# A change to a kernel

A Trainium2 kernel in raw Bass. Each change is traced through the code before it is run; then its result is given, and at the end why.

## The inputs

From the reference program:

~~~python
D_MODEL = 1024
BATCH = 1
SEQ = 256
DEPTH = 2
GLA_HEADS = 4
GLA_VW = D_MODEL // 2
GLA_DV = GLA_VW // GLA_HEADS
GLA_KW = GLA_VW // 2
GLA_DK = GLA_KW // GLA_HEADS
GLA_LORA = 16
GLA_TAU = 16.0
GLA_CHUNK = 64
RWKV_W = D_MODEL - GLA_VW
RWKV_HEAD = 64
RWKV_HEADS = RWKV_W // RWKV_HEAD
RWKV_W_LORA = 32
RWKV_A_LORA = 32
RWKV_G_LORA = 96
RWKV_LNX_EPS = 64e-5
ATT_HEADS = 8
ATT_HEAD = D_MODEL // ATT_HEADS
IDX_HEADS = 8
IDX_DIM = 64
TOPK_MAX = 256
Q_BLOCK = 128
ROPE_THETA = 10000.0
NEG = -1e30
PEER_HEADS = 8
PEER_DKEY = 128
PEER_NKEYS = 128
PEER_N_EXPERTS = PEER_NKEYS * PEER_NKEYS
PEER_TOPK = 16
PEER_TOKEN_BLOCK = 128
DN_ALPHA = (2 * DEPTH) ** 0.25
DN_BETA = (8 * DEPTH) ** -0.25
LN_EPS = 1e-5
N_EVEN = (DEPTH + 1) // 2
N_ODD = DEPTH // 2
GLA_SPLITS = (GLA_KW, GLA_KW, GLA_VW, GLA_VW, GLA_LORA)
RWKV_SPLITS = (RWKV_W, RWKV_W, RWKV_W, RWKV_W_LORA, RWKV_A_LORA, RWKV_G_LORA)
GLA_IN = sum(GLA_SPLITS)
RWKV_IN = sum(RWKV_SPLITS)
F32 = jnp.float32
def setup_inputs(seed=0):
    out = dict(first_inputs(seed))
    for name, value in second_inputs(seed + 1).items():
        if name != "x":
            out[name + "_2"] = value
    return out
def setup_inputs(seed=0):
    import zlib
    import numpy as np
    out = dict(_drawn_inputs(seed))
    spreads = {}
    factors = {'gla_a_b': 3.246,
     'rwkv_w2': 8.0,
     'rwkv_lnx_b': 2.705,
     'norm_mix_g_2': 3.392,
     'conv_b_2': 11.827,
     'conv_ln_g_2': 18.013,
     'conv_ln_b_2': 16.28,
     'hgrn_onorm_g_2': 8.0,
     'norm_xa_g_2': 8.0,
     'norm_mem_g_2': 7.655,
     'router_group_b_2': 64.0,
     'router_expert_b_2': 43.904,
     'final_norm_g_2': 7.858,
     'norm_ffn_g_2': 8.0,
     'router_group_w_2': 3.857,
     'router_expert_w_2': 3.713,
     'moe_w_gate_2': 3.492,
     'moe_w_up_2': 3.306,
     'moe_w_down_2': 3.3}
    for name, (base, spread) in spreads.items():
        noise = np.random.default_rng([zlib.crc32(name.encode()), seed]).standard_normal(out[name].shape)
        drawn = base * np.exp(spread * noise) if base else spread * noise
        out[name] = jnp.asarray(drawn.astype(out[name].dtype))
    for name, factor in factors.items():
        out[name] = (out[name] * factor).astype(out[name].dtype)
    return out
~~~

## The kernel

This version passes the check below. Parts that the changes do not touch are left out, as marked.

~~~python
from contextlib import ExitStack
import numpy as np
import concourse.bass as bass
from concourse import mybir
ALU = mybir.AluOpType
ACT = mybir.ActivationFunctionType
AXX = mybir.AxisListType.X
F32 = mybir.dt.float32
U32 = mybir.dt.uint32
I32 = mybir.dt.int32
F32R = mybir.dt.float32r
BF16 = mybir.dt.bfloat16
P = 128
T = 256
TT = T // P
D = 1024
KD = D // P
# ... lines 18 to 28 left out
NKEYS = 128
# ... lines 30 to 33 left out
NSLOT = 4
JC = 2
TG = 32
JG = 8
PEER_SLOTS = NKEYS // JC
# ... lines 39 to 73 left out
NCONST = _at
# ... lines 75 to 79 left out
SEQ = {}
_n = 0
for _i, _name in enumerate(FIX):
    SEQ[_name] = _n
# ... lines 84 to 115 left out
def two_blocks(nc, x, mem, consts, cols, rows, small, subk, wfix, peer, moe, gtab, ctab, kvtab, out):
# ... lines 117 to 119 left out
    xtok = nc.alloc_sbuf_tensor("xtok", [P, TT, D], F32)
    xT_at = -(-nc.sbuf_base // 32) * 32
    xT = nc.alloc_sbuf_tensor("xT", [P, KD, T], F32)
    xT_r = nc.alloc_sbuf_tensor_at("xT_rounded", [P, KD * T], F32R, offset=xT_at)
    con = nc.alloc_sbuf_tensor("con", [P, NCONST], F32)
# ... lines 125 to 134 left out
    ps = nc.alloc_psum_tensor("ps", [P, 8, 512], F32)
# ... lines 136 to 160 left out
    def bank(b, *shape):
        v = ps[:, b, :]
        n = 1
        for d in shape:
            n *= d
        v = v[:, 0:n] if shape else v
        if len(shape) == 2:
            return v.rearrange("p (a b) -> p a b", a=shape[0])
        if len(shape) == 3:
            return v.rearrange("p (a b c) -> p a b c", a=shape[0], b=shape[1])
        return v
# ... lines 172 to 180 left out
    def S(name):
        if name not in sems:
            sems[name] = nc.alloc_semaphore(name)
        return sems[name]
    full = [S(f"slot{s}_loaded") for s in range(NSLOT)]
# ... lines 186 to 207 left out
    def chunk_wait(pe, n):
        pe.wait_ge(full[n % NSLOT], 16 * (n // NSLOT + 1))
# ... lines 210 to 234 left out
        for tt in range(TT):
# ... lines 236 to 240 left out
    def take_transposed(dve, dst, use, gain=None):
        for tt in range(TT):
# ... lines 243 to 252 left out
    def pe_turn_tile(pe, src, use, tt):
        pe.wait_ge(S("z_ready"), TILE_Z[use] + tt + 1)
        for q in range(2):
            for k in range(4):
                c = (4 * q + k) * P
                last = pe.transpose(ps[:, 2 * tt + q, k * P:(k + 1) * P], src[:, tt, c:c + P], ident)
            last.then_inc(S("tile_turned"), 1)
    def pe_tile_taken(pe, use, tt):
        pe.wait_ge(S("tile_by_dve"), TILE_DVE[use] + tt + 1)
        pe.wait_ge(S("tile_by_act"), TILE_ACT[use] + tt + 1)
    def dve_take_tile(dve, use, tt):
        gain, bias = TILE_GAIN[use]
        if bias:
            dve.wait_ge(S("norm_cols_in"), 1)
        dve.wait_ge(S("tile_turned"), TILE_PE[use] + 2 * tt + 1)
        for k in range(4):
            dst, src = xT[:, k, tt * P:(tt + 1) * P], ps[:, 2 * tt, k * P:(k + 1) * P]
            if bias:
                last = dve.tensor_scalar(dst, src, col(gain, k), col(bias, k), ALU.mult, ALU.add)
            else:
                last = dve.tensor_scalar(dst, src, col(gain, k), None, ALU.mult)
        last.then_inc(S("tile_by_dve"), 1)
    def act_take_tile(act, use, tt):
        gain, bias = TILE_GAIN[use]
        if bias:
            act.wait_ge(S("norm_cols_in"), 1)
        act.wait_ge(S("tile_turned"), TILE_PE[use] + 2 * tt + 2)
        for k in range(4, 8):
            dst, src = xT[:, k, tt * P:(tt + 1) * P], ps[:, 2 * tt + 1, (k - 4) * P:(k - 3) * P]
            if bias:
                last = act.activation(dst, src, ACT.Identity, bias=col(bias, k), scale=col(gain, k))
            else:
                last = act.activation(dst, src, ACT.Copy, scale=col(gain, k))
        last.then_inc(S("tile_by_act"), 1)
# ... lines 287 to 303 left out
    def dve_rows_gained(dve, use, rows_in):
        dve.wait_ge(S("tile_turned"), TILE_PE[use] + 4)
        dve.wait_ge(S("lnrow_in"), rows_in)
        link(dve.tensor_tensor(xtok[:, :, :], xtok[:, :, :], over(lnrow[:, 0, :], 1, TT), ALU.mult))
        link(dve.tensor_tensor(xtok[:, :, :], xtok[:, :, :], over(lnrow[:, 1, :], 1, TT), ALU.add))
        dve.sem_inc(S("x_ready"), 1)
    def pe_channels(pe, w, c0, n, rhs, b, o, kd=KD):
# ... lines 311 to 316 stand in the diff
                             start=(k == 0), stop=(k == kd - 1))
        return last
    def slot(name, cols_, kd=KD):
        return ring[:, SEQ[name] % NSLOT, 0:kd * cols_].rearrange("p (k n) -> p k n", k=kd)
# ... lines 321 to 394 left out
    catT = A(12048, KD, T)
# ... lines 396 to 406 stand in the diff
    def even_clear(pool):
# ... lines 408 to 416 left out
                       rows[0:1, o:o + 2 * D].to_broadcast([P, 2 * D])).then_inc(S("lnrow_in"), 16)
# ... lines 418 to 427 stand in the diff
        pe.transpose(ps[:, 7, 0:n], lnrow[0:n, 0, 0:P], ident[0:n, 0:n]).then_inc(S("norm_rows_turned"), 1)
# ... lines 429 to 437 left out
        def pair_of_tiles(name):
            chunk_wait(pe, SEQ[name])
            for h in range(2):
                b = turn()
                for i in range(2):
                    last = pe_channels(pe, slot(name, 512), (2 * h + i) * P, P, xT, b, i * T)
                last.then_inc(mm, 1)
        def two_token_tiles(name):
            chunk_wait(pe, SEQ[name])
            for tt in range(TT):
                pe_tokens(pe, slot(name, 512), 0, 512, xT, tt, turn()).then_inc(mm, 1)
        pair_of_tiles("gqk")
        chunk_wait(pe, SEQ["gsm"])
        w = slot("gsm", 176)
        b = turn()
        pe_channels(pe, w, 0, 16, xT, b, 0)
        pe_channels(pe, w, 16, 32, xT, b, T).then_inc(mm, 1)
        b = turn()
# ... lines 456 to 462 stand in the diff
        last.then_inc(S("gz_mm"), 1)
# ... lines 464 to 467 left out
        for tt in range(TT):
# ... lines 469 to 472 left out
        for h2 in range(2):
            for i in range(2):
                for tt in range(TT):
                    q = slice(64 * h2, 64 * h2 + 64)
# ... lines 477 to 490 left out
        for tt in range(TT):
# ... lines 492 to 514 left out
        for tt in range(TT):
# ... lines 516 to 519 left out
        for tt in range(TT):
# ... lines 521 to 533 left out
        for tt in range(TT):
# ... lines 535 to 649 left out
        for tt in range(TT):
# ... lines 651 to 685 left out
        for tt in range(TT):
            pe.wait_ge(S("cat_ready"), tt + 1)
            for k in range(4):
                last = pe.transpose(ps[:, tt, k * P:(k + 1) * P], cat[:, tt, 512 + k * P:512 + (k + 1) * P], ident)
# ... lines 690 to 695 stand in the diff
    def even_scalar(act):
# ... lines 697 to 744 left out
        for tt in range(TT):
# ... lines 746 to 797 left out
        for tt in range(TT):
            act.wait_ge(S("tile_turned"), tt + 1)
            act.copy(catT[:, 0:4, tt * P:(tt + 1) * P], bank(6 + tt, 4, P)).then_inc(S("tile_by_act"), 1)
        for tt in range(TT):
            std_on_scalar(act, f"lnx.{tt}", lst[:, 1, 8 * tt:8 * tt + 8])
            act.wait_ge(S("tile_turned"), 3 + tt)
# ... lines 804 to 815 stand in the diff
# ... lines 816 to 818 left out
        for i in range(2):
            for c in range(NC64):
                q = slice(c * C64, (c + 1) * C64)
# ... lines 822 to 869 left out
        for tt in range(TT):
# ... lines 871 to 1044 left out
        for tt in range(TT):
# ... lines 1046 to 1061 left out
        for tt in range(TT):
            dve.wait_ge(S("eo_mm"), tt + 1)
            for h in range(2):
                xs = xtok[:, tt, 512 * h:512 * h + 512]
                last = dve.scalar_tensor_tensor(xs, xs, ALPHA, bank(4 + 2 * h + tt), ALU.mult, ALU.add)
# ... lines 1067 to 1073 stand in the diff
    cand = A(4096, TT, 8, 256)
    qTp = A(8192, 8, T)
# ... lines 1076 to 1101 left out
    def memory_turned(pe):
        pe.wait_ge(S("mem_normed"), 1)
        pe.wait_ge(S("h_gelu"), PEER_SLOTS)
        for tt in range(TT):
# ... lines 1106 to 1110 left out
    def memory_group(pe, g):
        name, h = ("xk0", "xk1", "xv0", "xv1")[g // 2], g % 2
        b = 5 if g == 7 else 4 + g % 4
        if h == 0:
            chunk_wait(pe, SEQ[name])
# ... lines 1116 to 1124 left out
        for tt in range(TT):
# ... lines 1126 to 1146 left out
        for tt in range(TT):
# ... lines 1148 to 1153 left out
        for tt in range(TT):
            last = dve.tensor_scalar(memtok[:, tt, :], memtok[:, tt, :], rsm_m[:, tt:tt + 1], None, ALU.mult)
        last.then_inc(S("mem_normed"), 1)
    def load_memory(pool):
        pool.wait_ge(S("h_mm"), JC * PEER_SLOTS)
        pool.dma_start(memtok, mem.rearrange("(a p) d -> p a d", p=P)).then_inc(S("mem_in"), 16)
    lnst2, lnst5 = A(23680, TT, 16), A(23648, TT, 16)
    xn1 = A(0, TT, D)
    GROUPS = T // 8
    SHARE = TG // 8
    BLOCK = JG // JC
    NB = 4
# ... lines 1166 to 1186 left out
    def u_raw(c, j):
# ... lines 1188 to 1206 stand in the diff
            for c in range(2):
                q = slice(64 * c, 64 * c + 64)
                for h4 in range(2):
                    for h in range(4):
                        last = pe.matmul(ps[:, 4 * tt + 2 * c + h4, h * P:(h + 1) * P],
                                         qTp[q, 4 * h4 + h, tt * P:(tt + 1) * P], skT[q, 4 * h4 + h, :],
                                         start=True, stop=True)
                    last.then_inc(S("psc_mm"), 1)
        hb, gb = PEER_SLOTS * l, GROUPS * l
        def experts_h(c):
            if c >= 2:
                pe.wait_ge(S("h_gelu"), hb + c - 1)
            for j in range(JC):
                m = JC * (hb + c) + j
                pe.wait_ge(S("w1_lo"), m + 1)
                for k in range(KD):
# ... lines 1223 to 1244 left out
        def tile_y(c, j, tt):
            m = JC * (hb + c) + j
            q = slice(tt * P, (tt + 1) * P)
            for h in range(2):
                d = slice(512 * h, 512 * h + 512)
                last = three_passes(pe, bank(4 + 2 * tt + h), (coef_hi[c % 2][:, j, q], coef_lo[c % 2][:, j, q]),
                                    (v_hi[m % NB][:, d], v_lo[m % NB][:, d]),
                                    c == 0 and j == 0, c == PEER_SLOTS - 1 and j == JC - 1)
            return last
        def experts_y(c):
            pe.wait_ge(S("coef"), hb + c + 1)
            for j in range(JC):
                m = JC * (hb + c) + j
                pe.wait_ge(S("w2_lo"), m + 1)
                for tt in range(TT):
# ... lines 1260 to 1271 stand in the diff
        for c in range(PEER_SLOTS):
            experts_h(c)
            if c == SLOTS_AT:
                turn_slots()
# ... lines 1276 to 1282 stand in the diff
        last_experts_y()
    def peer_scalar(act, l):
        hb, gb = PEER_SLOTS * l, GROUPS * l
        def round_x():
            act.wait_ge(S("tile_by_dve"), TILE_DVE[f"xtp{l}"] + 2)
            act.wait_ge(S("tile_by_act"), TILE_ACT[f"xtp{l}"] + 2)
            act.copy(xT_hi, xT[:, :, :]).then_inc(S("x_hi"), 1)
# ... lines 1290 to 1296 stand in the diff
            act.copy(s_sb[:, tt, 8 * c + 4 * h4:8 * c + 4 * h4 + 4, :], bank(b, 4, P)).then_inc(S("psc_ev"), 1)
        def split_u(c, j):
            m = JC * (hb + c) + j
            if j == 0:
                act.wait_ge(*u_loaded(l, c))
            if c >= 2:
                act.wait_ge(S("h_mm"), m - NB + 1)
            act.copy(u_hi[m % NB], u_raw(c, j)).then_inc(S("w1_hi"), 1)
        def gelu(c):
            q = c // BLOCK
            act.wait_ge(S("h_mm"), JC * (hb + c + 1))
            if c % BLOCK == 0 and q >= 2:
                act.wait_ge(h_stored[q % 2], 16 * (8 * l + q // 2))
            at = c % BLOCK * JC
            act.activation(h_out[q % 2][:, at:at + JC, :], bank(c % 2, JC, T), ACT.Gelu).then_inc(S("h_gelu"), 1)
            if c % BLOCK == BLOCK - 1:
                act.wait_ge(S("h_gelu"), hb + c + 1)
# ... lines 1314 to 1326 left out
        def split_v(c, j):
            m = JC * (hb + c) + j
            if j == 0:
                act.wait_ge(*v_loaded(l, c))
# ... lines 1331 to 1344 stand in the diff
            for j in range(JC):
                split_u(c, j)
        for c in range(PEER_SLOTS):
            if c + 2 < PEER_SLOTS:
                split_u(c + 2, 0)
            if c == PEER_SLOTS - 1:
# ... lines 1351 to 1354 left out
            if c + 2 < PEER_SLOTS:
# ... lines 1356 to 1361 left out
        for c in range(1, PEER_SLOTS):
# ... lines 1363 to 1369 left out
        for tt in range(TT):
            std_on_scalar(act, f"lnf{l}.{tt}", lnst2[:, tt, 14:15])
            if l == 0:
# ... lines 1373 to 1378 stand in the diff
        def split_x():
            dve.wait_ge(S("x_hi"), l + 1)
            dve.wait_ge(S("tile_by_act"), TILE_ACT[f"xtp{l}"] + 2)
            if l == 1:
                dve.wait_ge(S("kv_stored"), 32)
            dve.tensor_tensor(xT_lo, xT[:, :, :], xT_hi.bitcast(F32), ALU.subtract).then_inc(S("x_split"), 1)
        def residue_u():
            nonlocal done
            for j in range(JC):
                m = JC * (hb + done) + j
                dve.wait_ge(S("w1_hi"), m + 1)
                dve.tensor_tensor(u_lo[m % NB], u_raw(done, j), u_hi[m % NB].bitcast(F32), ALU.subtract)\
# ... lines 1391 to 1415 left out
        for tt in range(TT):
# ... lines 1417 to 1422 left out
        for tt in range(TT):
# ... lines 1424 to 1490 left out
        def residue_v(c, j):
            m = JC * (hb + c) + j
            dve.wait_ge(S("w2_hi"), m + 1)
            dve.tensor_tensor(v_lo[m % NB], v_raw(c, j), v_hi[m % NB].bitcast(F32), ALU.subtract).then_inc(S("w2_lo"), 1)
        def residue_coef(c):
            at = c % BLOCK * JC
            dve.wait_ge(S("coef_hi"), hb + c + 1)
            dve.tensor_tensor(coef_lo[c % 2], h_in[c // BLOCK % 2][:, at:at + JC, :], coef_hi[c % 2].bitcast(F32),
                              ALU.subtract).then_inc(S("coef"), 1)
        for c in range(PEER_SLOTS):
# ... lines 1501 to 1508 left out
        for tt in range(TT):
            dve.wait_ge(S("y_tile"), TT * l + tt + 1)
            for h in range(2):
# ... lines 1512 to 1517 stand in the diff
                dve_take_tile(dve, "xto", tt)
            else:
                dve.wait_ge(S("lnrow_in"), 64)
                link(dve.tensor_tensor(xtok[:, tt, :], xtok[:, tt, :], lnrow[:, 0, :], ALU.mult))
                link(dve.tensor_tensor(xtok[:, tt, :], xtok[:, tt, :], lnrow[:, 1, :], ALU.add))
                link(dve_tile_rms(dve, f"n1.{tt}", xtok[:, tt, :], lnst5[:, tt, :], xn1[:, tt, :]))
                dve.sem_inc(S("z_ready"), 1)
# ... lines 1525 to 1530 stand in the diff
        def load_u(c):
            if c >= 4:
                sp.wait_ge(S("w1_lo"), JC * (hb + c - 3))
            elif c % 2 == 0:
                last = before_peer[l]
                name, count = used[at_seq[last - (last - (3, 0)[c // 2]) % NSLOT]]
                sp.wait_ge(S(name), count)
            sp.dma_start(half_slot(c % 4), peer[hb + c, :, 0:2048]).then_inc(half_full[c % 4], 16)
        def load_v(c):
            if c >= 8:
                sp.wait_ge(S("w2_lo"), JC * (hb + c - 7))
            elif c < 4:
                sp.wait_ge(S("w1_lo"), JC * (hb + PEER_SLOTS - 4 + c + 1))
            elif c < 6:
                for q in range(2):
                    sp.wait_ge(h_stored[q], 16 * (8 * l + 8))
            else:
                sp.wait_ge(S("h_mm"), JC * (hb + PEER_SLOTS))
            sp.dma_start(half_slot(c % 8), peer[hb + c, :, 2048:4096]).then_inc(half_full[c % 8], 16)
        def load_block(b):
            q = b % 2
            if b >= 2:
                sp.wait_ge(S("coef"), hb + BLOCK * (b - 1))
            else:
                for n in range(2):
                    sp.wait_ge(g_stored[n], 16 * (4 * l + 4))
            sp.wait_ge(h_stored[q], 16 * (8 * l + b // 2 + 1))
# ... lines 1558 to 1576 left out
        for tt in range(TT):
# ... lines 1578 to 1593 left out
    def odd_tensor(pe):
        def into(n, tt):
            name, w = (("oqi", 512), ("okv", 328), ("oq0", 512), ("oq1", 512))[n]
            chunk_wait(pe, SEQ[name])
# ... lines 1598 to 1610 left out
        for tt in range(TT):
# ... lines 1612 to 1621 left out
        for tt in range(TT):
# ... lines 1623 to 1639 left out
        def turn_weights(tt):
            pe.wait_ge(S("odd_vector"), ODD_DVE["op"] + 4 * tt)
            for st in range(tt + 1):
                for h in range(8):
                    last = pe.transpose(ps[:, 2 * st + h // 4, (h % 4) * P:(h % 4 + 1) * P],
                                        logit[:, h, st * P:(st + 1) * P], ident)
            last.then_inc(S("odd_tensor"), 1)
        def attend(tt):
            pe.wait_ge(S("odd_vector"), ODD_DVE["opt_ev"] + 4 * tt)
            for h4 in range(2):
                b = (2, 3)[h4] if tt == 0 else h4
                for st in range(tt + 1):
                    last = pe.matmul(ps[:, b, :], kv_raw[:, st, P:2 * P], pT[:, st, h4 * 512:(h4 + 1) * 512],
                                     start=(st == 0), stop=(st == tt))
            last.then_inc(S("odd_tensor"), 1)
# ... lines 1655 to 1660 stand in the diff
        logits(0)
# ... lines 1662 to 1674 left out
    def odd_scalar(act):
# ... lines 1676 to 1681 left out
        for tt in range(TT):
# ... lines 1683 to 1694 left out
        weights(1)
# ... lines 1696 to 1702 stand in the diff
            a = rotA[:, 0:2 * n * half].rearrange("p (h e) -> p h e", e=half)
# ... lines 1704 to 1713 left out
        for tt in range(TT):
# ... lines 1715 to 1726 left out
        for tt in range(TT):
# ... lines 1728 to 1751 left out
        for tt in range(TT):
# ... lines 1753 to 1766 left out
            for st in range(tt + 1):
                for h4 in range(2):
                    last = dve.tensor_copy(pT[:, st, h4 * 512:(h4 + 1) * 512], bank(2 * st + h4))
# ... lines 1770 to 1775 left out
        for tt in range(TT):
            dve.wait_ge(S("oo_tile"), tt + 1)
            for h in range(2):
                xs = xtok[:, tt, 512 * h:512 * h + 512]
                last = dve.scalar_tensor_tensor(xs, xs, ALPHA, bank(4 + 2 * h + tt), ALU.mult, ALU.add)
# ... lines 1781 to 1787 stand in the diff
    gc, gr = A(0, TT, D), A(2048, TT, D)
# ... lines 1789 to 1810 left out
    mT = A(8312, KD, T)
    IN2 = ["w2f", "w2q", "w2a", "w2g", "w2i", "w2gr", "w2gc0", "w2gc1", "w2gq0", "w2gq1"]
# ... lines 1813 to 1816 left out
    def load_second(pool):
        pool.wait_ge(S("cat_ready"), 1)
# ... lines 1819 to 1829 stand in the diff
            if g >= 4:
                pe.wait_ge(S("in2_ev"), g - 3)
            if name in ("w2f", "w2q", "w2a", "w2g"):
                for i in range(2):
                    last = pe_channels(pe, slot(name, 512), (2 * h + i) * P, P, xT, g % 4, i * T)
            else:
                last = pe_tokens(pe, slot(name, 512), 0, 512, xT, h, g % 4)
            last.then_inc(S("in2_mm"), 1)
# ... lines 1838 to 1844 left out
        def turn_heads(src):
# ... lines 1846 to 1848 left out
            last.then_inc(st, 1)
        def turn_rows(src, b):
# ... lines 1851 to 1853 left out
            last.then_inc(st, 1)
        def earlier_blocks():
# ... lines 1856 to 1864 left out
            last.then_inc(st, 1)
        def state(c):
            q, tt = slice(C32 * (c % 4), C32 * (c % 4) + C32), c // 4
# ... lines 1868 to 1871 left out
            last.then_inc(st, 1)
        def output(tt):
            pe.wait_ge(S("second_vector"), M2_DVE["s2" if tt == 0 else "s6"])
            for h in range(4):
                last = pe.matmul(ps[:, 6 + tt, h * P:(h + 1) * P], ATm[:, h, tt, :], iv[:, tt, h * P:(h + 1) * P],
                                 start=True, stop=False, skip_group_check=True)
                for c in range(4 * tt, 4 * tt + 4):
                    if c > 0:
                        q = C32 * (c % 4)
# ... lines 1881 to 1888 stand in the diff
# ... lines 1889 to 1891 left out
        projection(8)
        earlier_blocks()
        projection(9)
        projection(10)
# ... lines 1896 to 1898 left out
        projection(11)
        state(2)
        state(3)
        projection(12)
        state(4)
        state(5)
        projection(13)
# ... lines 1906 to 1920 left out
        def branch(name, lhs, tt, b):
            chunk_wait(pe, SEQ[name])
# ... lines 1923 to 1925 left out
        def turn_merged(tt):
            pe.wait_ge(S("second_vector"), M2_DVE[f"m{tt}"])
            for k in range(KD):
                last = pe.transpose(ps[:, 2 * tt + k // 4, k % 4 * P:(k % 4 + 1) * P], gc[:, tt, k * P:(k + 1) * P], ident)
            last.then_inc(st, 1)
# ... lines 1931 to 1936 left out
        branch("ho", ohT, 0, 2).then_inc(st, 1)
        branch("co", ucT, 1, 4)
        turn_merged(0)
        branch("ho", ohT, 1, 6).then_inc(st, 1)
        for tt in range(TT):
# ... lines 1942 to 1955 stand in the diff
# ... lines 1956 to 1958 left out
        def projected(g):
            name, h = IN2[g // 2], g % 2
            dst, fn = dsts[name]
            act.wait_ge(S("in2_mm"), g + 1)
            if name in ("w2f", "w2q", "w2a", "w2g"):
# ... lines 1964 to 1973 left out
        def output_rows(tt):
            act.wait_ge(S("second_tensor"), M2_PE[f"o{tt}"])
# ... lines 1976 to 2004 left out
        act.wait_ge(S("second_tensor"), M2_PE["kd_t"])
# ... lines 2006 to 2013 left out
        act.wait_ge(S("second_tensor"), M2_PE["ct"])
# ... lines 2015 to 2024 left out
        act.wait_ge(S("second_tensor"), M2_PE["uc"])
        act.copy(ucT[:, :, P:T], bank(5, 4, P)).then_inc(sc, 1)
        projected(19)
        act.wait_ge(S("second_tensor"), M2_PE["oh"])
        act.copy(ohT[:, :, P:T], bank(7, 4, P)).then_inc(sc, 1)
        for tt in range(TT):
            act.wait_ge(S("second_tensor"), M2_PE[f"mt{tt}"])
# ... lines 2032 to 2040 stand in the diff
# ... lines 2041 to 2048 left out
        dve.wait_ge(S("tile_turned"), TILE_PE["xt1"] + 4)
# ... lines 2050 to 2107 left out
        def state_steps(*steps):
            for c in steps:
                dve.wait_ge(S("second_tensor"), M2_PE[f"st{c}"])
# ... lines 2111 to 2127 left out
        dve.wait_ge(S("second_tensor"), M2_PE["off"])
# ... lines 2129 to 2154 left out
        dve.wait_ge(S("second_tensor"), M2_PE["uc"])
        dve.tensor_copy(ucT[:, :, 0:P], bank(4, 4, P)).then_inc(sv, 1)
        dve.tensor_tensor(o_h, o_h, gsil, ALU.mult).then_inc(sv, 1)
        dve.wait_ge(S("second_tensor"), M2_PE["oh"])
        dve.tensor_copy(ohT[:, :, 0:P], bank(6, 4, P)).then_inc(sv, 1)
        for tt in range(TT):
            dve.wait_ge(S("second_tensor"), M2_PE[f"y{tt}"])
# ... lines 2162 to 2167 left out
            dve.wait_ge(S("second_tensor"), M2_PE[f"mt{tt}"])
            dve.tensor_copy(mT[:, 0:4, tt * P:(tt + 1) * P], bank(2 * tt, 4, P)).then_inc(sv, 1)
        for tt in range(TT):
# ... lines 2171 to 2176 stand in the diff
        for h in range(2):
            xs = xtok[:, tt, 512 * h:512 * h + 512]
            last = dve.tensor_tensor(xs, xs, bank(banks[h]), ALU.add)
        link(last)
    kxT, vx, qxT = A(4096, KD, T), A(6144, TT, D), A(8192, KD, T)
    sx, pxT, oxT = A(10240, 8, T), A(12288, 4, TT, T), A(14336, KD, T)
    lnst7 = A(18456, TT, 16)
    hx, hy = A(18440, 8), A(18448, 8)
    def load_memory_kv(pool):
        pool.wait_ge(S("kv_stored"), 32)
# ... lines 2187 to 2203 stand in the diff
                for e in range(2):
                    last = pe.matmul(ps[:, h, tt * T:(tt + 1) * T], qxT[:, 2 * h + e, tt * P:(tt + 1) * P],
                                     kxT[:, 2 * h + e, :], start=(e == 0), stop=(e == 1))
            last.then_inc(S("xs_ready"), 1)
        def turn_weights(h):
# ... lines 2209 to 2215 stand in the diff
            pe.wait_ge(S("xp_taken"), h + 1)
            for e in range(2):
                for st in range(TT):
# ... lines 2219 to 2226 stand in the diff
        logits(1)
        turn_weights(0)
        query(3)
# ... lines 2230 to 2236 left out
        turn_weights(3)
# ... lines 2238 to 2243 stand in the diff
                    if tt == 0 and h == 0 and k % 2 == 0:
                        pe.wait_ge(S("xo_in"), k // 2 + 1)
                    last = pe.matmul(bank(4 + 2 * h + tt), oxT[:, k, tt * P:(tt + 1) * P], w[:, k, :],
# ... lines 2247 to 2257 stand in the diff
                last = act.activation(sx[:, 2 * h + tt, :], ps[:, h, tt * T:(tt + 1) * T], ACT.Exp,
                                      bias=hx[:, 2 * h + tt:2 * h + tt + 1], scale=256 ** -0.5)
# ... lines 2260 to 2266 stand in the diff
        take_query(2)
# ... lines 2268 to 2273 left out
        take_weights(2)
# ... lines 2275 to 2283 stand in the diff
            link(dve.tensor_reduce(m, bank(h, 2, T), AXX, ALU.max))
# ... lines 2285 to 2305 left out
        for tt in range(TT):
# ... lines 2307 to 2312 stand in the diff
    COLS_S = 2 * T + WINDOW
    NUNIT = 6
    w_hi, w_lo = ([AR(2048 * n + 1024 * m, 1024) for n in range(NUNIT)] for m in range(2))
    xs_hi, xs_lo = (AR(12288 + 8 * COLS_S * m, 8 * COLS_S).rearrange("p (k c) -> p k c", k=KD) for m in range(2))
# ... lines 2317 to 2325 left out
    both = A(R_AT + 392, TT, 32)
    cnt, upto, before, over_, nth = (A(R_AT + 456 + 32 * n, 32) for n in range(5))
# ... lines 2328 to 2357 left out
    def moe_full(kind, b):
        n = SEQ["moe"] + CHUNK_NO[kind, b]
        return full[n % NSLOT], 16 * (n // NSLOT + 1)
    def unit_raw(m):
        kind, b, i = UNITS[m]
        return ring[:, (SEQ["moe"] + CHUNK_NO[kind, b]) % NSLOT, 1024 * i:1024 * i + 1024]
    def first_done(b):
        return UNIT_NO["up", b, 3] + 1
    def down_done(b):
# ... lines 2367 to 2374 stand in the diff
                last = pe.matmul(ps[:, 4, 64 * tt:64 * tt + 36], xT[:, k, tt * P:(tt + 1) * P], w[:, k, :],
                                 start=(k == 0), stop=(k == KD - 1))
# ... lines 2377 to 2385 left out
        for k in range(KD):
# ... lines 2387 to 2434 left out
    def moe_scalar(act):
# ... lines 2436 to 2442 left out
        def window_hi(b):
            if b > 0:
# ... lines 2445 to 2452 stand in the diff
        for k in range(KD):
# ... lines 2454 to 2460 left out
        act.wait_ge(S("xs_lo"), KD)
# ... lines 2462 to 2504 left out
        take_rows(BLOCKS - 1)
# ... lines 2506 to 2513 stand in the diff
            last = dve.tensor_scalar(iota512[:, c * P:(c + 1) * P], K("iota"), float(c * P), None, ALU.add)
# ... lines 2515 to 2537 left out
        for tt in range(TT):
            last = dve.max(v8[:, tt, :], ing[:, tt, :])
        link(last)
        for tt in range(TT):
# ... lines 2542 to 2565 left out
        for tt in range(TT):
            last = dve.tensor_scalar(to_sorted[:, tt, :], iota512, pos[0][:, tt:tt + 1], None, ALU.is_equal)
        link(last)
        for tt in range(TT):
# ... lines 2570 to 2592 left out
        dve.wait_ge(S("xs_lo"), KD)
# ... lines 2594 to 2641 left out
        for tt in range(TT):
# ... lines 2643 to 2661 left out
        for tt in range(TT):
# ... lines 2663 to 2665 left out
    def load_moe(sp):
        base = SEQ["moe"]
        def load(n, of):
            s = (base + n) % NSLOT
            sp.dma_start(ring[:, s, :], of).then_inc(full[s], 16)
# ... lines 2671 to 2676 left out
        for n, (kind, b) in enumerate(CHUNKS):
            if n < NSLOT:
                name, count = used[at_seq[base + n - NSLOT]]
                sp.wait_ge(S(name), count)
            else:
                sp.wait_ge(S("mo_lo"), UNIT_NO[CHUNKS[n - NSLOT] + (3,)] + 1)
            if b == NEXP and not spare:
                sp.wait_ge(S("tables"), 1)
                spare += [sp.value_load(eq_i[0:1, q:q + 1], min_val=0, max_val=NEXP - 1) for q in range(3)]
# ... lines 2686 to 2689 left out
    def store(sp):
        for tt in range(TT):
            sp.wait_ge(S("out_ready"), tt + 1)
            sp.dma_start(out[tt * P:(tt + 1) * P, :], fo[:, tt, :]).then_inc(S("stored"), 16)
        sp.wait_ge(S("stored"), 32)
    def load_fixed(sp, first, last):
        for n in range(first, last):
            peer_done = [l for l in range(2) if 0 <= n - after_peer[l] < NSLOT]
            for l in peer_done:
                sp.wait_ge(S("w2_lo"), JC * (PEER_SLOTS * l + PEER_SLOTS - 6 + 2 * (n - after_peer[l])))
# ... lines 2700 to 2706 stand in the diff
            name = at_seq[n]
            s = SMALL_CHUNK.get(name, SLOT)
            sp.dma_start(ring[:, n % NSLOT, 0:s], wfix[FIX.index(name), :, 0:s]).then_inc(full[n % NSLOT], 16)
    with block_ctx as block:
        @block.sync
        def _(sp):
            load_fixed(sp, 0, after_peer[0])
            load_peer(sp, 0)
            load_fixed(sp, after_peer[0], after_peer[1])
            load_peer(sp, 1)
            load_fixed(sp, after_peer[1], SEQ["moe"])
            load_moe(sp)
            store(sp)
# ... lines 2720 to 2838 left out
~~~

## The check

Each version is built for the chip and then run in the instruction-level simulator with its race detector on. The run must end, and the outputs must be finite and agree with the reference within bounds. A version can fail by a data race, a semaphore race, a deadlock, NaN or inf, wrong values, a read of memory that it has not written, or a refusal by the build. The simulator fills memory that was never written with NaN and refuses most reads of bytes that still belong to an earlier tile. The race detector takes semaphore waits and drains, with what follows from them, as order. Queue order serves between TensorE's matmuls and transposes, except in the row-tile case below; on another engine it does not order a compute instruction's write after an earlier compute instruction's read, whatever the distance. It also counts as data races, when nothing orders them, two engines on one PSUM bank and 32-partition quadrant, reads included; two matmuls from different row tiles of one tiling mode into one bank and quadrant; and two Pool instructions in which different Q7 cores both read or both write the same 16 partitions, the cores being counted from each operand's start partition. A wait on an engine's compute instruction covers its earlier compute instructions. Most reads of SBUF or PSUM bytes last written under another tensor's name are refused, padding included.

## Change 1, to the kernel above

~~~diff
--- before.py
+++ after.py
@@ -311,6 +311,12 @@
         for k in range(kd):
             last = pe.matmul(ps[0:n, b, o:o + T], w[:, k, c0:c0 + n], rhs[:, k, :], start=(k == 0), stop=(k == kd - 1))
         return last
+    def pe_channels_tile(pe, w, c0, n, rhs, tt, b, o):
+        q = slice(tt * P, (tt + 1) * P)
+        for k in range(KD):
+            last = pe.matmul(ps[0:n, b, o + tt * P:o + (tt + 1) * P], w[:, k, c0:c0 + n], rhs[:, k, q],
+                             start=(k == 0), stop=(k == KD - 1))
+        return last
     def pe_tokens(pe, w, c0, n, lhs, tt, b, kd=KD):
         for k in range(kd):
             last = pe.matmul(ps[:, b, 0:n], lhs[:, k, tt * P:(tt + 1) * P], w[:, k, c0:c0 + n],
@@ -396,11 +402,12 @@
     lnst = A(21600, TT, 16)
     def even_loads(act):
         act.dma_start(xtok[:, :, :], x.rearrange("(a p) d -> p a d", p=P)).then_inc(S("x_in"), 16)
-        act.dma_start(con[:, 0:2 * P], consts[:, 0:2 * P]).then_inc(S("const_in"), 16)
+        act.dma_start(con[:, 0:2 * P], consts[:, 0:2 * P]).then_inc(S("ident_in"), 16)
         o = ROWS["mix0_g"][0]
         act.dma_start(lnrow[0:8 * len(NORM_COLS), 0, 0:P],
                       rows[0, o:o + D * len(NORM_COLS)].rearrange("(c p) -> c p", p=P)).then_inc(S("norm_rows_in"), 16)
-        act.dma_start(con[:, 2 * P:], consts[:, 2 * P:]).then_inc(S("const_in"), 16)
+        act.wait_ge(full[0], 16)
+        act.dma_start(con[:, 2 * P:], consts[:, 2 * P:]).then_inc(S("small_in"), 16)
         act.dma_start(colp[:, 0:NCOLS], cols).then_inc(S("small_in"), 16)
         act.dma_start(smallw[:, :], small).then_inc(S("small_in"), 16)
         act.dma_start(rowS[:, 0:1152], rows[0:1, 0:1152].to_broadcast([P, 1152])).then_inc(S("small_in"), 16)
@@ -418,10 +425,12 @@
     def load_sub_keys(pool, l):
         if l > 0:
             pool.wait_ge(S("psc_mm"), 8 * l)
+        else:
+            pool.wait_ge(S("small_in"), 64)
         pool.dma_start(skT[:, :, :], subk[l].rearrange("p (h n) -> p h n", h=8)).then_inc(S("subk_in"), 16)
     def even_tensor(pe):
         pe.wait_ge(S("x_in"), 16)
-        pe.wait_ge(S("const_in"), 32)
+        pe.wait_ge(S("ident_in"), 16)
         pe_transpose_tokens(pe, xtok, "xt0")
         n = 8 * len(NORM_COLS)
         pe.wait_ge(S("norm_rows_in"), 16)
@@ -456,7 +465,7 @@
         pe_channels(pe, w, 48, 32, xT, b, 0)
         pe_channels(pe, w, 80, 96, xT, b, T).then_inc(mm, 1)
         pe.wait_ge(ev, 3)
-        pe.wait_ge(S("small_in"), 48)
+        pe.wait_ge(S("small_in"), 64)
         for i in range(2):
             last = pe.matmul(ps[:, 4, i * T:(i + 1) * T], sw("gla_w2", 16)[:, i * P:(i + 1) * P], galT[0:16, :],
                              start=True, stop=True)
@@ -690,6 +699,8 @@
             last.then_inc(S("tile_turned"), 1)
             pe.wait_ge(S("tile_by_act"), 3 + tt)
             for h in range(2):
+                if (tt, h) == (1, 1):
+                    pe_turn_tile(pe, xtok, "xtp0", 0)
                 chunk_wait(pe, SEQ[f"eo{h}"])
                 last = pe_tokens(pe, slot(f"eo{h}", 512), 0, 512, catT, tt, 4 + 2 * h + tt)
             last.then_inc(S("eo_mm"), 1)
@@ -804,12 +815,11 @@
             act.copy(catT[:, 4:8, tt * P:(tt + 1) * P], bank(tt, 4, P)).then_inc(S("tile_by_act"), 1)
         for tt in range(TT):
             std_on_scalar(act, f"ln0.{tt}", lnst[:, tt, 14:15])
-        for tt in range(TT):
             act_take_tile(act, "xtp0", tt)
     def even_vector(dve):
         take_transposed(dve, xT, "xt0")
         dve.wait_ge(S("gz_mm"), 1)
-        dve.wait_ge(S("small_in"), 48)
+        dve.wait_ge(S("small_in"), 64)
         for i in range(2):
             last = dve.tensor_scalar(gl_la[:, i, :], ps[:, 4, i * T:(i + 1) * T], col("gla_b", i), None, ALU.add)
         last.then_inc(S("even_vector"), 1)
@@ -1067,7 +1077,6 @@
             link(last)
             link(dve_tile_ln(dve, f"ln0.{tt}", xtok[:, tt, :], lnst[:, tt, :]))
             dve.sem_inc(S("z_ready"), 1)
-        for tt in range(TT):
             dve_take_tile(dve, "xtp0", tt)
         dve_rows_gained(dve, "xtp0", 16)
     s_sb = A(0, TT, 16, NKEYS)
@@ -1188,19 +1197,23 @@
         return half_slot(c % 4)[:, j * D:(j + 1) * D].rearrange("p (k e) -> p k e", k=KD)
     def v_raw(c, j):
         return half_slot(c % 8)[:, j * D:(j + 1) * D]
+    PQ_BANKS = (4, 6, 5, 7)
     def peer_tensor(pe, l):
-        for tt in range(TT):
-            pe_turn_tile(pe, xtok, f"xtp{l}", tt)
+        chunk_wait(pe, SEQ[f"pq{l}0"])
         for tt in range(TT):
             pe_tile_taken(pe, f"xtp{l}", tt)
-        g = 0
-        for name in (f"pq{l}0", f"pq{l}1"):
-            chunk_wait(pe, SEQ[name])
-            for h in range(2):
+            for g in range(2):
                 for i in range(2):
-                    last = pe_channels(pe, slot(name, 512), (2 * h + i) * P, P, xT, 4 + g, i * T)
-                last.then_inc(S("pq_mm"), 1)
-                g += 1
+                    if (tt, g, i) == (0, 1, 1):
+                        pe_turn_tile(pe, xtok, f"xtp{l}", 1)
+                    last = pe_channels_tile(pe, slot(f"pq{l}0", 512), (2 * g + i) * P, P, xT, tt, PQ_BANKS[g], i * T)
+                if tt == TT - 1:
+                    last.then_inc(S("pq_mm"), 1)
+        chunk_wait(pe, SEQ[f"pq{l}1"])
+        for g in range(2):
+            for i in range(2):
+                last = pe_channels(pe, slot(f"pq{l}1", 512), (2 * g + i) * P, P, xT, PQ_BANKS[2 + g], i * T)
+            last.then_inc(S("pq_mm"), 1)
         pe.wait_ge(S("pq_ev"), 4 * l + 4)
         pe.wait_ge(S("subk_in"), 16 * l + 16)
         for tt in range(TT):
@@ -1260,12 +1273,12 @@
                     last = tile_y(c, j, tt)
                 last.then_inc(S("y_mm"), 1)
         def last_experts_y():
-            c = PEER_SLOTS - 1
-            pe.wait_ge(S("coef"), hb + c + 1)
-            pe.wait_ge(S("w2_lo"), JC * (hb + c) + JC)
             for tt in range(TT):
-                for j in range(JC):
-                    last = tile_y(c, j, tt)
+                for c in (PEER_SLOTS - 2, PEER_SLOTS - 1):
+                    pe.wait_ge(S("coef"), hb + c + 1)
+                    for j in range(JC):
+                        pe.wait_ge(S("w2_lo"), JC * (hb + c) + j + 1)
+                        last = tile_y(c, j, tt)
                 last.then_inc(S("y_tile"), 1)
         pe.wait_ge(S("psc_ev"), 8 * l + 8)
         pe.wait_ge(S("x_split"), l + 1)
@@ -1276,7 +1289,7 @@
             for g in groups_at(c):
                 gates(g)
         pe.wait_ge(S("g_ev"), gb + GROUPS)
-        for c in range(PEER_SLOTS - 1):
+        for c in range(PEER_SLOTS - 2):
             experts_y(c)
             if l == 0 and c == MEMORY_AT + 20:
                 memory_turned(pe)
@@ -1290,7 +1303,7 @@
         round_x()
         for g in range(4):
             act.wait_ge(S("pq_mm"), 4 * l + g + 1)
-            act.copy(qTp[:, 2 * g:2 * g + 2, :], bank(4 + g, 2, T)).then_inc(S("pq_ev"), 1)
+            act.copy(qTp[:, 2 * g:2 * g + 2, :], bank(PQ_BANKS[g], 2, T)).then_inc(S("pq_ev"), 1)
         for b in range(8):
             tt, c, h4 = b // 4, b // 2 % 2, b % 2
             act.wait_ge(S("psc_mm"), 8 * l + b + 1)
@@ -1331,14 +1344,14 @@
             if c == 1:
                 act.wait_ge(S("h_mm"), JC * (hb + PEER_SLOTS))
             if c >= 2:
-                act.wait_ge(S("y_mm"), m - NB + 1 - JC * l)
+                act.wait_ge(S("y_mm"), m - NB + 1 - 2 * JC * l)
             act.copy(v_hi[m % NB], v_raw(c, j)).then_inc(S("w2_hi"), 1)
         def round_coef(c):
             act.wait_ge(S("coef_full"), hb + c + 1)
             if c == 1:
                 act.wait_ge(S("h_mm"), JC * (hb + PEER_SLOTS))
             if c >= 2:
-                act.wait_ge(S("y_mm"), JC * (hb + c - 1 - l))
+                act.wait_ge(S("y_mm"), JC * (hb + c - 1 - 2 * l))
             at = c % BLOCK * JC
             act.copy(coef_hi[c % 2], h_in[c // BLOCK % 2][:, at:at + JC, :]).then_inc(S("coef_hi"), 1)
         for c in range(2):
@@ -1373,6 +1386,7 @@
                 act_take_tile(act, "xto", tt)
             else:
                 std_on_scalar(act, f"n1.{tt}", lnst5[:, tt, 14:15])
+                act_take_tile(act, "xt1", tt)
     def peer_vector(dve, l):
         hb, gb = PEER_SLOTS * l, GROUPS * l
         done, spent = 0, 0
@@ -1512,6 +1526,8 @@
                 xs = xtok[:, tt, 512 * h:512 * h + 512]
                 last = dve.scalar_tensor_tensor(xs, xs, ALPHA, bank(4 + 2 * tt + h), ALU.mult, ALU.add)
             link(last)
+            if (l, tt) == (1, 1):
+                dve_take_tile(dve, "xt1", 0)
             link(dve_tile_ln(dve, f"lnf{l}.{tt}", xtok[:, tt, :], lnst2[:, tt, :]))
             if l == 0:
                 dve.sem_inc(S("z_ready"), 1)
@@ -1525,6 +1541,7 @@
         if l == 0:
             dve_rows_gained(dve, "xto", 32)
         else:
+            dve_take_tile(dve, "xt1", 1)
             dve.sem_inc(S("x_ready"), 1)
     def load_peer(sp, l):
         hb, gb = PEER_SLOTS * l, GROUPS * l
@@ -1655,6 +1672,8 @@
         def project(tt):
             pe.wait_ge(S("odd_vector"), ODD_DVE["oo_ev"] + 4 * tt)
             for h in range(2):
+                if (tt, h) == (1, 1):
+                    pe_turn_tile(pe, xtok, "xtp1", 0)
                 chunk_wait(pe, SEQ[f"oo{h}"])
                 last = pe_tokens(pe, slot(f"oo{h}", 512), 0, 512, oT, tt, 4 + 2 * h + tt)
             last.then_inc(S("oo_tile"), 1)
@@ -1696,7 +1715,6 @@
         take_memory_group(act, 7)
         for tt in range(TT):
             std_on_scalar(act, f"ln1.{tt}", lnst3[:, tt, 14:15])
-        for tt in range(TT):
             act_take_tile(act, "xtp1", tt)
     def odd_vector(dve):
         def rotate(dst, src, n, half, cs, sn, dup=1):
@@ -1781,7 +1799,6 @@
             link(last)
             link(dve_tile_ln(dve, f"ln1.{tt}", xtok[:, tt, :], lnst3[:, tt, :]))
             dve.sem_inc(S("z_ready"), 1)
-        for tt in range(TT):
             dve_take_tile(dve, "xtp1", tt)
         dve_rows_gained(dve, "xtp1", 48)
     xn = lnrow
@@ -1819,11 +1836,18 @@
         o = ROWS["cln_g"][0]
         pool.dma_start(rowS[:, 0:1188], rows[0:1, o:o + 1188].to_broadcast([P, 1188])).then_inc(S("rows2_in"), 16)
     def mix2_tensor(pe):
-        for tt in range(TT):
-            pe_turn_tile(pe, xn1, "xt1", tt)
+        st = S("second_tensor")
+        chunk_wait(pe, SEQ["w2f"])
+        pe_turn_tile(pe, xn1, "xt1", 0)
         for tt in range(TT):
             pe_tile_taken(pe, "xt1", tt)
-        st = S("second_tensor")
+            for g in range(2):
+                for i in range(2):
+                    if (tt, g, i) == (0, 1, 1):
+                        pe_turn_tile(pe, xn1, "xt1", 1)
+                    last = pe_channels_tile(pe, slot("w2f", 512), (2 * g + i) * P, P, xT, tt, g, i * T)
+                if tt == TT - 1:
+                    last.then_inc(S("in2_mm"), 1)
         def projection(g):
             name, h = IN2[g // 2], g % 2
             chunk_wait(pe, SEQ[name])
@@ -1881,8 +1905,8 @@
                         last = pe.matmul(ps[q:q + C32, 6 + tt, h * P:(h + 1) * P], qd[:, h, c * C32:(c + 1) * C32],
                                          S32[c - 1][:, h, :], start=False, stop=True, skip_group_check=True)
             last.then_inc(st, 1)
-        for g in range(4):
-            projection(g)
+        projection(2)
+        projection(3)
         for g in range(4, 8):
             projection(g)
             score_row(2 * g - 8)
@@ -1942,14 +1966,14 @@
             pe.wait_ge(S("second_vector"), M2_DVE[f"mt_e{tt}"])
             pe.wait_ge(S("second_scalar"), M2_ACT[f"mt_e{tt}"])
             for h in range(2):
+                if (tt, h) == (1, 1):
+                    pe_turn_tile(pe, xn, "xxt", 0)
                 chunk_wait(pe, SEQ[f"mo{h}"])
                 last = pe_tokens(pe, slot(f"mo{h}", 512), 0, 512, mT, tt, 4 * tt + h)
                 if (tt, h) == (0, 0):
                     turn_merged(1)
             last.then_inc(S("mo_mm"), 1)
     def mix2_scalar(act):
-        for tt in range(TT):
-            act_take_tile(act, "xt1", tt)
         act.wait_ge(S("lb_in"), 1)
         act.activation(lbc[:, 0, :], lbc[:, 0, :], ACT.Sigmoid).then_inc(S("lb_sig"), 1)
         dsts = {"w2f": (f_, ACT.Sigmoid), "w2q": (qs, ACT.Silu), "w2a": (aT, ACT.Copy), "w2g": (sgT, ACT.Sigmoid),
@@ -2032,9 +2056,8 @@
             act.copy(mT[:, 4:8, tt * P:(tt + 1) * P], bank(2 * tt + 1, 4, P)).then_inc(sc, 1)
         for tt in range(TT):
             std_on_scalar(act, f"nx.{tt}", lnst6[:, tt, 14:15])
+            act_take_tile(act, "xxt", tt)
     def mix2_vector(dve):
-        for tt in range(TT):
-            dve_take_tile(dve, "xt1", tt)
         sv = S("second_vector")
         link(dve.tensor_tensor(lbc[:, 0, :], colp[:, COLS["lb0"][0]:COLS["lb0"][0] + 4],
                                colp[:, COLS["lb1"][0]:COLS["lb1"][0] + 4], ALU.subtract))
@@ -2171,6 +2194,7 @@
             add_to_x(dve, S("mo_mm"), tt, (4 * tt, 4 * tt + 1))
             link(dve_tile_rms(dve, f"nx.{tt}", xtok[:, tt, :], lnst6[:, tt, :], xn[:, tt, :]))
             dve.sem_inc(S("z_ready"), 1)
+            dve_take_tile(dve, "xxt", tt)
         dve.sem_inc(S("x_ready"), 1)
     def add_to_x(dve, done, tt, banks):
         dve.wait_ge(done, tt + 1)
@@ -2187,17 +2211,24 @@
         pool.wait_ge(S("x_ready"), 5)
         pool.dma_start(kxT, kvtab[0].rearrange("p (k t) -> p k t", k=KD)).then_inc(S("kv_in"), 16)
         pool.dma_start(vx, kvtab[1].rearrange("p (a d) -> p a d", a=TT)).then_inc(S("kv_in"), 16)
+    XQ_BANKS = (6, 7, 4, 5)
     def xa_tensor(pe):
-        for tt in range(TT):
-            pe_turn_tile(pe, xn, "xxt", tt)
-        for tt in range(TT):
-            pe_tile_taken(pe, "xxt", tt)
         def query(h):
             name = f"xq{h // 2}"
             chunk_wait(pe, SEQ[name])
             for i in range(2):
-                last = pe_channels(pe, slot(name, 512), (2 * (h % 2) + i) * P, P, xT, 4 + h, i * T)
+                last = pe_channels(pe, slot(name, 512), (2 * (h % 2) + i) * P, P, xT, XQ_BANKS[h], i * T)
             last.then_inc(S("xa_mm"), 1)
+        chunk_wait(pe, SEQ["xq0"])
+        for tt in range(TT):
+            pe_tile_taken(pe, "xxt", tt)
+            for h in range(2):
+                for i in range(2):
+                    if (tt, h, i) == (0, 1, 1):
+                        pe_turn_tile(pe, xn, "xxt", 1)
+                    last = pe_channels_tile(pe, slot("xq0", 512), (2 * h + i) * P, P, xT, tt, XQ_BANKS[h], i * T)
+                if tt == TT - 1:
+                    last.then_inc(S("xa_mm"), 1)
         def logits(h):
             pe.wait_ge(S("xa_ev"), h + 1)
             for tt in range(TT):
@@ -2209,7 +2240,7 @@
             pe.wait_ge(S("xp"), h + 1)
             for st in range(TT):
                 for tt in range(TT):
-                    last = pe.transpose(ps[:, 4 + h, st * T + tt * P:st * T + (tt + 1) * P],
+                    last = pe.transpose(ps[:, XQ_BANKS[h], st * T + tt * P:st * T + (tt + 1) * P],
                                         sx[:, 2 * h + tt, st * P:(st + 1) * P], ident)
             last.then_inc(S("xp_turned"), 1)
         def values(h):
@@ -2219,8 +2250,6 @@
                     last = pe.matmul(ps[:, h, e * T:(e + 1) * T], vx[:, st, h * T + e * P:h * T + (e + 1) * P],
                                      pxT[:, h, st, :], start=(st == 0), stop=(st == TT - 1))
             last.then_inc(S("xv_mm"), 1)
-        query(0)
-        query(1)
         pe.wait_ge(S("kv_in"), 32)
         logits(0)
         query(2)
@@ -2238,6 +2267,8 @@
         values(3)
         for tt in range(TT):
             for h in range(2):
+                if (tt, h) == (1, 1):
+                    pe_turn_tile(pe, xn, "xft", 0)
                 chunk_wait(pe, SEQ[f"xo{h}"])
                 w = slot(f"xo{h}", 512)
                 for k in range(KD):
@@ -2247,11 +2278,9 @@
                                      start=(k == 0), stop=(k == KD - 1))
             last.then_inc(S("xo_mm"), 1)
     def xa_scalar(act):
-        for tt in range(TT):
-            act_take_tile(act, "xxt", tt)
         def take_query(h):
             act.wait_ge(S("xa_mm"), h + 1)
-            act.copy(qxT[:, 2 * h:2 * h + 2, :], bank(4 + h, 2, T)).then_inc(S("xa_ev"), 1)
+            act.copy(qxT[:, 2 * h:2 * h + 2, :], bank(XQ_BANKS[h], 2, T)).then_inc(S("xa_ev"), 1)
         def exponentials(h):
             act.wait_ge(S("xs"), h + 1)
             for tt in range(TT):
@@ -2260,7 +2289,7 @@
             last.then_inc(S("xexp"), 1)
         def take_weights(h):
             act.wait_ge(S("xp_turned"), h + 1)
-            act.copy(pxT[:, h, :, :], bank(4 + h, 2, T)).then_inc(S("xp_taken"), 1)
+            act.copy(pxT[:, h, :, :], bank(XQ_BANKS[h], 2, T)).then_inc(S("xp_taken"), 1)
         take_query(0)
         take_query(1)
         exponentials(0)
@@ -2275,9 +2304,8 @@
         take_weights(3)
         for tt in range(TT):
             std_on_scalar(act, f"nf.{tt}", lnst7[:, tt, 14:15])
+            act_take_tile(act, "xft", tt)
     def xa_vector(dve):
-        for tt in range(TT):
-            dve_take_tile(dve, "xxt", tt)
         def maxima(h):
             dve.wait_ge(S("xs_ready"), h + 1)
             m = hx[:, 2 * h:2 * h + 2]
@@ -2307,6 +2335,7 @@
             add_to_x(dve, S("xo_mm"), tt, (4 + tt, 6 + tt))
             link(dve_tile_rms(dve, f"nf.{tt}", xtok[:, tt, :], lnst7[:, tt, :], xn[:, tt, :]))
             dve.sem_inc(S("z_ready"), 1)
+            dve_take_tile(dve, "xft", tt)
         dve.sem_inc(S("x_ready"), 1)
     BLOCKS = NEXP + 3
     WINDOW = 128
@@ -2367,8 +2396,8 @@
         return UNIT_NO["down", b, 3] + 1
     def moe_tensor(pe):
         for tt in range(TT):
-            pe_turn_tile(pe, xn, "xft", tt)
-        for tt in range(TT):
+            if tt == 1:
+                pe_turn_tile(pe, xn, "xft", 1)
             pe_tile_taken(pe, "xft", tt)
             w = sw("router").rearrange("p (k n) -> p k n", k=KD)
             for k in range(KD):
@@ -2445,8 +2474,6 @@
                 act.wait_ge(S("mo_used"), first_done(b - 1))
             at = act.value_load(tab_i[0:1, b:b + 1], min_val=0, max_val=2 * T)
             act.copy(x_hi_b, xs_hi[:, :, bass.ds(at, WINDOW)].bitcast(F32)).then_inc(S("mo_x_hi"), 1)
-        for tt in range(TT):
-            act_take_tile(act, "xft", tt)
         act.copy(xn_hi, xn[:, :, :]).then_inc(S("xn_hi"), 1)
         for m in range(4):
             split_hi(m)
@@ -2506,8 +2533,6 @@
         for tt in range(TT):
             std_on_scalar(act, f"fn.{tt}", lnst8[:, tt, 14:15])
     def moe_vector(dve):
-        for tt in range(TT):
-            dve_take_tile(dve, "xft", tt)
         dve.wait_ge(S("xn_hi"), 1)
         dve.tensor_tensor(xn_lo, xn[:, :, :], xn_hi.bitcast(F32), ALU.subtract).then_inc(S("xn_lo"), 1)
         for c in range(4):
@@ -2700,7 +2725,7 @@
             if at_seq[n] in ("pq00", "pq01"):
                 sp.wait_ge(pairs[1].mm, 30)
             if n == 1:
-                sp.wait_ge(S("x_in"), 16)
+                sp.wait_ge(full[0], 16)
             if n >= NSLOT and not peer_done:
                 name, count = used[at_seq[n - NSLOT]]
                 sp.wait_ge(S(name), count)
~~~

### Trace

1. Hunks in order.
 - New `pe_channels_tile`: 128 columns per matmul.
 - `even_loads`: `const_in` splits into `ident_in` (16) and a fourth `small_in`; ACT waits on `full[0]`.
 - `load_sub_keys` waits on `small_in` 64.
 - PE waits `ident_in` 16 and `small_in` 64; DVE waits `small_in` 64.
 - `even_tensor`, `project`, mo loop, xo loop: `pe_turn_tile(..., 0)` before (1,1), banks 0 and 1.
 - ACT and DVE tile takes move into the norm loops.
 - `peer_tensor`: `PQ_BANKS` (4,6,5,7), first chunk per token tile.
 - `last_experts_y` covers two chunks; `y_mm` offsets become 2*l.
 - `mix2_tensor`: w2f per tile, banks 0 and 1.
 - `xa_tensor`: `XQ_BANKS` (6,7,4,5), xq0 per tile.
 - `moe_tensor`: turns only tile 1.
 - `load_fixed`: n == 1 waits on `full[0]`.

2. Constants. `ident_in` gets one DMA, and PE waits 16. `small_in` gets con tail, colp, smallw and rowS: 4 x 16 = 64, the value of all three printed waits, so no partial count is used. Does anyone read `con[:, 2P:]` before 64? PE runs "xt0", norm rows, gqk and gsm first: identity and weights only. DVE runs `take_transposed` without gain, then waits `gz_mm` and 64. The early ACT and Pool lines are left out; nothing printed reads the tail early.

3. `act.wait_ge(full[0], 16)`: can different increments meet it? Chunk 0's load adds 16 with no wait in front. Chunk 4 adds the next 16, only after `used[gqk]`, itself behind PE's `chunk_wait` of 16. The first 16 are therefore always chunk 0's. Deadlock? SP's n = 0 load needs nothing from ACT, and x, identity and norm rows are issued before the wait. Both new waits end.

4. Even tail. For tt=1 PE increments `tile_turned` to 4, waits `tile_by_act` 4, issues eo0 into bank 5, then turns xtp0 tile 0 into banks 0 and 1. ACT's catT reads of bank 0 and bank 1 raised `tile_by_act` to 3 and 4, so both banks are free. Counts: the catT increments 3 and 4 still come before the xtp0 pair on each semaphore. The turn needs `z_ready` for tile 0; DVE gets there from `eo_mm` 1 and ACT's `ln0.0`, neither of which needs `eo_mm` 2. ACT then takes tile 0 before `ln0.1`, and DVE takes tile 0 before waiting `eo_mm` 2; PE's turn precedes eo1. No cycle.

5. Peer queries. At tt=0, g=0 writes bank 4 and g=1 writes bank 6. Residual reads of tile 0 are banks 4+2h = 4, 6, finished before `z_ready` tile 0. Tile 1 uses 5 and 7, finished before its `z_ready`, which PE meets in the turn at (0,1,1), before chunk 1 writes banks 5 and 7. The turn writes 2 and 3, and `pe_tile_taken` follows before tile 1's matmuls. Does `start` in bank 4 at column 128 spoil columns 0..127? The Trainium skill's PSUM page says a first matmul clears bits over the bank, not data, and each earlier group is already complete. `pq_mm` rises four times per layer, the first two at tt=1 in g order; ACT reads `PQ_BANKS[g]`. Score matmuls on all banks wait `pq_ev` 4l+4.

6. Expert tail. `experts_y` now runs c = 0..61: 124 increments per layer. Layer 0, c=63, j=1: m=127, wait 127-3 = 124, reachable. Middle, c=30, j=0: m=60, wait 57, the increment for m=56, the same slot m%4=0. Layer 1, c=2, j=0: m=132, 132-3-4 = 125, the layer's first. c=63, j=1: 255-7 = 248 = 2*124. `round_coef(63)`: layer 0 gives 2*62 = 124, layer 1 gives 2*(64+63-1-2) = 248; c=2 in layer 1 gives 126. The two deferred chunks hold m%4 = 0..3 and both `coef_hi` buffers, so nothing is overwritten before tt=1 reads it again. `start` is only at c=0, `stop` only at c=63, j=1, in banks 4+2tt+h. Calls hooked to other values of c are in part left out; the printed one is MEMORY_AT+20, a value not shown.

7. Odd `project(1)`: turn xtp1 tile 0 into banks 0 and 1. `attend(1)` used 0 and 1, and the wait on `oo_ev` + 4 covers their evacuation. ACT must pass `take_memory_group(7)` before `ln1.0`. Where PE issues group 7 is left out; it uses bank 5, the bank of project(1)'s first result, which suggests it is issued earlier but does not show it. The page gives no line that makes a cycle.

8. mix2 start. DVE in layer 1 at tt=1 waits `y_tile` 4, adds, then takes xt1 tile 0. PE's turn follows all y matmuls, needs w2f (SP waits only `w2_lo` counts up to 256) and `z_ready` from tile 0. ACT runs lnf1.0, n1.0, take 0, lnf1.1: matching DVE's order. w2f tile 0 writes banks 0 and 1 only after `pe_tile_taken(0)`, so both readers have finished. Tile 1 goes to 2 and 3, and projection(2) and (3) write there after it is taken. `in2_mm` still gets g=0, 1, then 2, 3. `x_ready` moved behind take 1; that take needs only the PE turn, which waits for no `x_ready`.

9. mo and xa. mo tile 0 is in banks 0 and 1; the xxt turn waits `z_ready`, after DVE's add read them. mo tile 1 is in 4 and 5, so queries of tile 0 go to 6 and 7. Those held branch results, read before m1, which `turn_merged(1)` already waited for. Query 2 in bank 4 follows `z_ready` of tile 1. Tile 1's turn uses 2 and 3, whose mT data `mt_e1` covers. `turn_weights` and `take_weights` share `XQ_BANKS[h]`, after that head's query was copied. `kv_in` depends on `x_ready` 5, now after take 1, and PE issues that turn before it waits `kv_in`: no circle. xa_mm order 1, 2 is kept.

10. xo and MoE. The xft turn at (1,1) uses 0 and 1; all four `xo_in` counts were met at (0,0), so heads' banks are read. Router tile 0 in bank 4 follows DVE's add of banks 4 and 6. Tile 1 turns into 2 and 3, also covered by `xo_in`. Does ACT's `xn_hi` copy lose its order? ACT's xft take of tile 1 still precedes it in program order with the `tile_turned` wait behind `z_ready` 12. DVE's rewrite of `xn` for "nf" follows `xo_mm`, which covers PE's older reads of it.

11. Weighing. No printed line gives a race, a cycle or a wrong count. The riskiest access is the xt1 projection into banks 0 and 1, just vacated by the transposes; `pe_tile_taken(pe, "xt1", tt)` closes it. Leftover risk is in unseen readers of the con tail, unseen `small_in` or `y_mm` waits, and group 7's place. The forecast is a pass.

Verdict before the run: it passes the check (chance of passing: 80 in 100).

### Result

The version passed the check. It also gave the right result on a Trainium2 chip.

## Why change 1 passed

A near version failed with a data race:

~~~text
PsumBankConflict: PSUM bank conflict (core 0): PE WRITE(ps) and the earlier DVE READ(ps) both use PSUM bank 5, partitions 0-31, and nothing orders them: the earlier instruction is DVE instruction #263 and engine PE is only synchronized with DVE instructions through #262.
[cut]
~~~

From that version to this one (the hunks that bear on the fault; 6 others are left out):

~~~diff
--- before.py
+++ after.py
@@ -1198,4 +1198,5 @@
     def v_raw(c, j):
         return half_slot(c % 8)[:, j * D:(j + 1) * D]
+    PQ_BANKS = (4, 6, 5, 7)
     def peer_tensor(pe, l):
         chunk_wait(pe, SEQ[f"pq{l}0"])
@@ -1206,5 +1207,5 @@
                     if (tt, g, i) == (0, 1, 1):
                         pe_turn_tile(pe, xtok, f"xtp{l}", 1)
-                    last = pe_channels_tile(pe, slot(f"pq{l}0", 512), (2 * g + i) * P, P, xT, tt, 4 + g, i * T)
+                    last = pe_channels_tile(pe, slot(f"pq{l}0", 512), (2 * g + i) * P, P, xT, tt, PQ_BANKS[g], i * T)
                 if tt == TT - 1:
                     last.then_inc(S("pq_mm"), 1)
@@ -1212,5 +1213,5 @@
         for g in range(2):
             for i in range(2):
-                last = pe_channels(pe, slot(f"pq{l}1", 512), (2 * g + i) * P, P, xT, 6 + g, i * T)
+                last = pe_channels(pe, slot(f"pq{l}1", 512), (2 * g + i) * P, P, xT, PQ_BANKS[2 + g], i * T)
             last.then_inc(S("pq_mm"), 1)
         pe.wait_ge(S("pq_ev"), 4 * l + 4)
@@ -1303,5 +1304,5 @@
         for g in range(4):
             act.wait_ge(S("pq_mm"), 4 * l + g + 1)
-            act.copy(qTp[:, 2 * g:2 * g + 2, :], bank(4 + g, 2, T)).then_inc(S("pq_ev"), 1)
+            act.copy(qTp[:, 2 * g:2 * g + 2, :], bank(PQ_BANKS[g], 2, T)).then_inc(S("pq_ev"), 1)
         for b in range(8):
             tt, c, h4 = b // 4, b // 2 % 2, b % 2
~~~

The rule comes from the check and the PSUM page: two engines on one bank and 32-partition quadrant, reads included, need an order.

The tightest place is the start of `peer_tensor`. PE begins token tile 0's queries while DVE may still be reading tile 1's residual from `bank(4 + 2 * h + tt)`, which is banks 5 and 7. At that point PE has waited only for tile 0 (`pe_tile_taken(pe, f"xtp{l}", tt)`), so only DVE's reads of banks 4 and 6 are covered. `PQ_BANKS = (4, 6, 5, 7)` sends tile 0's groups 0 and 1 to exactly banks 4 and 6. Banks 5 and 7 are written only from `pq{l}1`, after `pe_turn_tile(pe, xtok, f"xtp{l}", 1)` has waited on tile 1's `z_ready`, which DVE raises after those reads.

The near version wrote `4 + g`, so group 1 at tile 0 hit bank 5 before that turn. The message names PE WRITE and DVE READ on bank 5. Likely #262 is DVE's last instruction for tile 0's take and #263 the first residual read of tile 1 (h = 0), in layer 0. ACT's copy from `bank(PQ_BANKS[g], 2, T)` follows the same map.

The trace in hindsight. Step 5 decided it: it set query banks 4 and 6 against residual banks 5 and 7 and closed them with the turn at (0,1,1). Step 11 named the xt1 projection as riskiest, while the near run broke at the pq banks that step 5 had closed. Recounted: 62 chunks give 124 `y_mm` increments per layer, and layer 1's first wait is 132 - 3 - 4 = 125. Step 3 assumed gqk is chunk 0, step 7 guessed group 7's place, and steps 9 and 10 leaned on branch and `xo_in` lines left out. The pass settles these for the simulator, with the doubts over the con tail and unseen `small_in` or `y_mm` waits; on the chip it shows a right result only.

To carry over. When matmuls of one token tile are moved ahead of the other tile's evacuation, list the PSUM banks the other engine may still be reading for that later tile, and check that each early write lands only in banks covered by a wait already passed.
